# A change to a kernel

A Trainium2 kernel in raw Bass. Each change is traced through the code before it is run; then its result is given, and at the end why.

## The inputs

From the reference program:

~~~python
D_MODEL = 2048
BATCH = 1
SEQ = 128
DEPTH = 1
DEC_BATCH = 1
DEC_SEQ = 512
PAST_LEN = 256
GRID_W = 64
N_HEADS = 16
Q_LORA = 512
KV_LORA = 256
D_NOPE = 128
D_ROPE = 64
D_V = 128
ROPE_FREQS = D_ROPE // 4
ROPE_BASE = 10000.0
Q_BLOCK = 128
GM_WIDTH = 2048
GM_GROUPS = 8
GM_GC = GM_WIDTH // GM_GROUPS
CHUNK = 128
N_EXPERTS = 16
D_FF_EXPERT = D_MODEL // 2
EC_FACTOR = 2
IN_SPLITS = (Q_LORA, KV_LORA, D_ROPE, GM_WIDTH, GM_WIDTH, D_MODEL, D_MODEL)
IN_WIDTH = sum(IN_SPLITS)
EPS = 1e-6
kernel_name = "hybrid_mla_gmlp_ec_diffusion_step"
_drawn_inputs = setup_inputs
def setup_inputs(seed: int = 0) -> dict:
    key = jax.random.key(seed)
    ks = jax.random.split(key, 32)
    f = jnp.float32
    nrm = lambda k, shape, s: jax.random.normal(k, shape, f) * s
    L, D, H = DEPTH, D_MODEL, N_HEADS
    return {
        'x_prompt': nrm(ks[0], (BATCH, SEQ, D), 1.0),
        'x_sample': nrm(ks[1], (DEC_BATCH, DEC_SEQ, D), 1.0),
        'c': nrm(ks[2], (DEC_BATCH, D), 1.0),
        'cache_ckv': nrm(ks[3], (DEC_BATCH, L, PAST_LEN, KV_LORA), 1.0),
        'cache_krope': nrm(ks[4], (DEC_BATCH, L, PAST_LEN, D_ROPE), 1.0),
        'c_ctx': nrm(ks[5], (D,), 1.0),
        'g_attn': 1.0 + nrm(ks[6], (L, D), 0.02),
        'g_ffn': 1.0 + nrm(ks[7], (L, D), 0.02),
        'w_ada': nrm(ks[8], (L, D, 6 * D), 0.5 * D ** -0.5),
        'b_ada': nrm(ks[9], (L, 6 * D), 0.02),
        'w_in': nrm(ks[10], (L, D, IN_WIDTH), D ** -0.5),
        'g_qa': 1.0 + nrm(ks[11], (L, Q_LORA), 0.02),
        'w_qb': nrm(ks[12], (L, Q_LORA, H * (D_NOPE + D_ROPE)), Q_LORA ** -0.5),
        'g_kv': 1.0 + nrm(ks[13], (L, KV_LORA), 0.02),
        'w_uk': nrm(ks[14], (L, KV_LORA, H, D_NOPE), KV_LORA ** -0.5),
        'w_uv': nrm(ks[15], (L, KV_LORA, H, D_V), KV_LORA ** -0.5),
        'w_o_mla': nrm(ks[16], (L, H * D_V, D), (H * D_V) ** -0.5),
        'g_sgu': 1.0 + nrm(ks[17], (L, GM_WIDTH), 0.02),
        'w_s': nrm(ks[18], (L, GM_GROUPS, CHUNK, CHUNK), CHUNK ** -0.5),
        'b_s': 1.0 + nrm(ks[19], (L, GM_GROUPS, CHUNK), 0.02),
        'w_o_gm': nrm(ks[20], (L, GM_WIDTH, D), GM_WIDTH ** -0.5),
        'w_out': nrm(ks[21], (L, D, D), D ** -0.5),
        'w_router': nrm(ks[22], (L, D, N_EXPERTS), D ** -0.5),
        'w_e1': nrm(ks[23], (L, N_EXPERTS, D, D_FF_EXPERT), D ** -0.5),
        'w_e3': nrm(ks[24], (L, N_EXPERTS, D, D_FF_EXPERT), D ** -0.5),
        'w_e2': nrm(ks[25], (L, N_EXPERTS, D_FF_EXPERT, D), D_FF_EXPERT ** -0.5),
        'g_final': 1.0 + nrm(ks[26], (D,), 0.02),
    }
def setup_inputs(seed=0):
    import zlib
    import numpy as np
    out = dict(_drawn_inputs(seed))
    spreads = {}
    factors = {'cache_ckv': 8.0,
     'cache_krope': 8.0,
     'g_attn': 2.893,
     'g_ffn': 8.0,
     'g_qa': 8.0,
     'w_qb': 2.703,
     'g_kv': 2.708,
     'w_uk': 3.105,
     'g_sgu': 8.0,
     'b_s': 8.0,
     'g_final': 2.896}
    for name, (base, spread) in spreads.items():
        noise = np.random.default_rng([zlib.crc32(name.encode()), seed]).standard_normal(out[name].shape)
        drawn = base * np.exp(spread * noise) if base else spread * noise
        out[name] = __import__('jax').numpy.asarray(drawn.astype(out[name].dtype))
    for name, factor in factors.items():
        out[name] = (out[name] * factor).astype(out[name].dtype)
    return out
~~~

## The kernel

This version passes the check below. Parts that the changes do not touch are left out, as marked.

~~~python
from contextlib import ExitStack
import numpy as np
import concourse.bass as bass
from concourse import mybir
ALU = mybir.AluOpType
ACT = mybir.ActivationFunctionType
AX = mybir.AxisListType
F32 = mybir.dt.float32
F32R = mybir.dt.float32r
U32 = mybir.dt.uint32
P = 128
D = 2048
KT = D // P
N_CTX, N_LAT = 128, 512
N_TOK = N_CTX + N_LAT
TT = N_TOK // P
# ... lines 17 to 24 left out
EXPERTS, D_FF = 16, D // 2
CAP_LAT, CAP_CTX = 2 * N_LAT // EXPERTS, 2 * N_CTX // EXPERTS
SLOTS = CAP_LAT + CAP_CTX
NC = 512
KG = 4
# ... lines 30 to 46 left out
    def new(self, name, shape, dtype):
        size = 4 * int(np.prod(shape[1:]))
        t = self.nc.alloc_sbuf_tensor_at(name, list(shape), dtype, offset=self.at)
        self.at += (size + 31) // 32 * 32
        assert self.at <= SBUF_TO, (name, self.at)
        return t
# ... lines 53 to 55 left out
    def sem(name):
        made.append(nc.alloc_semaphore(name))
        return made[-1]
# ... lines 59 to 81 left out
def dense_piece(pe, st, n, g, wslot, W, x_hi, x_lo, acc, acc_ready, acc_free, evacuated, width=NC):
# ... lines 83 to 99 left out
def phase_front(nc, M, I, W, O):
    m = Map(nc, M.phase_at)
    hT_at = m.at
    M.hT_hi = m.new("hT_hi", [P, KT, N_TOK], F32R)
    M.hT_lo = m.new("hT_lo", [P, KT, N_TOK], F32R)
    M.hT_end = m.at
# ... lines 106 to 115 left out
    M.qk_at = m.at
# ... lines 117 to 133 left out
    M.qaT_hi, M.qaT_lo = (m.new(f"qaT_{h}", [P, KG, N_TOK], F32R) for h in ("hi", "lo"))
    m.at = kr_at
    M.krT_hi, M.krT_lo = (m.new(f"krT_{h}", [P, N_KEY], F32R) for h in ("hi", "lo"))
# ... lines 137 to 142 left out
    M.wv_at = m.at = kr_at + 2 * 4 * N_KEY
# ... lines 144 to 151 left out
    st = m.new("x_stats", [P, 4, TT], F32)
# ... lines 153 to 159 left out
    M.hw_raw = [part.new(f"hw_raw{n}", [P, split_width(n) + (0 if n else 2 * HW_V)], F32) for n in range(2)]
    M.hw_hi, M.hw_lo = (part.new(f"hw_{h}", [P, 2, HW_K + HW_N + HW_R], F32R) for h in ("hi", "lo"))
    first = Map(nc, M.phase_at)
    M.third_v = [first.new(f"v_{h}2", [P, KEYT, D_V], F32R) for h in ("hi", "lo")]
    M.ckvT_hi, M.ckvT_lo = (first.new(f"ckvT_{h}", [P, 2, N_KEY], F32R) for h in ("hi", "lo"))
    M.rope_table = Map(nc, W.hi_at + 8 * PIECE).new("rope_cols_sb", [P, 2, N_TOK], F32)
    M.hw_in, M.kv_in, M.tab_in = [M.pool_sem("hw_in0"), M.pool_sem("hw_in1")], M.pool_sem("kv_in"), M.pool_sem("tab_in")
    N_CH = 2 + 4 * D // NC
# ... lines 168 to 174 left out
    with ExitStack() as ctx:
        sem = phase_semaphores(ctx, nc, M)
        ps = [ctx.enter_context(nc.psum_tensor(f"i_ps{b}", [P, NC], F32)) for b in range(8)]
# ... lines 178 to 196 left out
        M.front_stored = [(st_sem[t], 16 * n_stores(N_CH)) for t in range(TT)] + [(mod_out, 64 * BLOCKS)]
# ... lines 198 to 261 left out
        def _(pool):
# ... lines 263 to 270 left out
            def mod_store(b):
                pool.wait_ge(b_row, b + 1)
                for j in range(4):
                    c0 = 2 * D + b * D + j * NC
# ... lines 275 to 644 left out
        def _(pe):
# ... lines 646 to 653 left out
            def ada(g, q):
# ... lines 655 to 658 left out
                for i in range(2):
                    k = 2 * q + i
                    for j in range(4):
                        c0 = i * 4 * 2 * P + j * 2 * P
# ... lines 663 to 787 left out
def phase_heads(nc, M, I, W):
# ... lines 789 to 801 left out
    M.x_raw_at = M.phase_at + 4 * (2 * KT + KG) * N_TOK
    M.x_raw = Map(nc, M.x_raw_at).new("xT_raw", [P, 2, KG, N_TOK], F32)
    M.proj_w_in, M.proj_x_in = [M.pool_sem(f"proj_w_in{b}") for b in range(4)], [M.pool_sem(f"proj_x_in{b}") for b in range(2)]
    M.x_hi, M.x_lo = (Map(nc, M.phase_at + 4 * h * KT * N_TOK).new(f"xT_{name}", [P, KT, N_TOK], F32R) for h, name in enumerate(("hi", "lo")))
    M.first_w_lo = Map(nc, M.phase_at + 4 * 2 * KT * N_TOK).new("w_first_lo", [P, PIECE], F32R)
# ... lines 807 to 821 left out
    with ExitStack() as ctx:
        sem = phase_semaphores(ctx, nc, M)
        pair = [ctx.enter_context(nc.psum_tensor(f"h_ps{b}", [P, 2, NC], F32)) for b in range(4)]
# ... lines 825 to 832 left out
        M.o_out = o_out
# ... lines 834 to 855 left out
        def own(n):
# ... lines 857 to 995 left out
        def _(dve):
# ... lines 997 to 1009 left out
            def rotate(j):
# ... lines 1011 to 1016 left out
                dve.tensor_tensor(dst[:, toks], pair[1][:, j % 2, 0:N_TOK // 2], table[:, 0, toks], ALU.mult).then_inc(rot_part, 1)
                for c in range(4):
                    dve.tensor_tensor(rot_sin[bass.ts(c, H), :], pair[1][bass.ts(c ^ 1, H), j % 2, 0:N_TOK // 2],
                                      table[bass.ts(c ^ 1, H), 1, toks], ALU.mult).then_inc(rot_part, 1)
                dve.wait_ge(rot_part, 5 * j + 5)
                dve.tensor_tensor(dst[:, toks], dst[:, toks], rot_sin[:], ALU.add).then_inc(rot_sum, 1)
            def evac_qr(n):
                dve.wait_ge(e_hi, 4 * n + 2 if n else 3)
                lo(qr[n % 2][own(n + 1), :], rot[n // 2 % 2][own(n), :], qr[n % 2][own(n), :]).then_inc(e_lo, 1)
# ... lines 1026 to 1035 left out
            def top(a, u):
                dve.wait_ge(s_done, tile(a, u))
                n_mx = (LT + 1) * a + u + 2
                if u == 0:
                    dve.tensor_reduce(red[:, 0, 1:2], ctx_scores(a), AX.X, ALU.max).then_inc(mx_ok, 1)
                dve.tensor_reduce(red[:, 0, cols(u)], lat_scores(a, u), AX.XY, ALU.max).then_inc(mx_ok, 1)
                dve.wait_ge(mx_ok, n_mx)
                both = slice(0, 2) if u == 0 else cols(u)
                dve.tensor_scalar(red[:, 1, both], red[:, 0, both], -SM_SCALE, None, ALU.mult).then_inc(neg_ok, 1)
            def divide(a, u):
                dve.wait_ge(exp_ok, tile(a, u))
                both = slice(0, 2) if u == 0 else cols(u)
                dve.reciprocal(red[:, 3, both], red[:, 2, both]).then_inc(inv_ok, 1)
# ... lines 1049 to 1051 left out
                dve.tensor_scalar(prob[u % 2][:], prob[u % 2][:], red[:, 3, cols(u)], None, ALU.mult).then_inc(p_ok, 1)
# ... lines 1053 to 1256 left out
def phase_projects(nc, M, I, W):
# ... lines 1258 to 1269 left out
    w_rp = m.new("w_router_by_row", [P, KT, EXPERTS], F32)
    shift_c = m.new("shift2_cols", [P, 2, KT], F32)
    ones = m.new("ones", [P, P], F32)
    M.shift_logit = m.new("shift_logit", [P, 2, EXPERTS], F32)
    M.squares = m.new("x_squares", [P, D // NC, TT], F32)
    M.logitT = m.new("logitT", [P, N_TOK], F32)
    M.part_sum = m.new("part_sum", [P, EXPERTS], F32)
    res_tmp, junk, xg_T, g_row = (more[:, t, :] for t in range(4))
    shift_w = junk.rearrange("p (k r e) -> p k r e", k=KT, r=2)
    first_xg = Map(nc, M.x_raw_at).new("xg_first", [P, 2, TT, NC], F32)
    third_xg = Map(nc, W.hi_at + 8 * PIECE).new("xg_third", [P, 4, NC], F32)
# ... lines 1281 to 1284 left out
    M.xg = [[wide(first_xg[:, i, t, :]) for t in range(TT)] for i in range(2)]
    M.xg.append([wide(third_xg[:, t, :] if t < 4 else more[:, t, :]) for t in range(TT)])
    M.xg.append([wide(last_xg[:, t, :]) for t in range(TT)])
    N_CH = D // NC
    GM, MLA, OUT = range(3)
    XT = {GM: M.obT, MLA: M.oaT, OUT: M.mT}
    WT = {GM: I["w_o_gm"], MLA: I["w_o_mla"], OUT: I["w_out"]}
    PER = KG * N_CH
    N_PIECES = 3 * PER
    M.ew_landed = [M.pool_sem(f"ew_landed{n}") for n in range(8)]
    with ExitStack() as ctx:
        new = phase_semaphores(ctx, nc, M)
        sem = lambda n: new(f"proj_{n}")
        ps = [ctx.enter_context(nc.psum_tensor(f"p_ps{b}", [P, NC], F32)) for b in range(8)]
# ... lines 1299 to 1306 left out
        gain_in, gain_ok, xg_ok, sq_ok = M.pool_sem("proj_gain_in"), sem("gain2_ok"), sem("xg_ok"), sem("sq_ok")
        xg_tr, xg_ev, logit, logit_sum = sem("xg_tr"), sem("xg_ev"), sem("logit"), sem("logit_sum")
        shift_mul, shift_sum, shift_ok = sem("shift_mul"), sem("shift_sum"), sem("shift_ok")
        part_zero, part_ok = sem("part_sum_zero"), sem("part_sum_ok")
        M.xn_stored, M.h2_stored = stored, [M.pool_sem(f"proj_h2_stored{i}") for i in range(D // NC)]
# ... lines 1312 to 1317 stand in the diff
            if t < TT - 1:
                engine.wait_ge(acc_ready, (TT - 1) * chunk(s, i) + t + 1)
# ... lines 1320 to 1327 left out
        def _(sp):
# ... lines 1329 to 1331 left out
            def load_x(s, g):
# ... lines 1333 to 1337 left out
                if s == OUT:
# ... lines 1339 to 1344 left out
            for n in range(KG, N_PIECES):
                load_w(n)
                s, r = n // PER, n % PER
                if s == MLA and r == KG:
                    sp.dma_start(w_r[:, :, 0:EXPERTS], I["w_router"][0].rearrange("(k p) n -> p k n", p=P)).then_inc(w_r_in, 16)
# ... lines 1350 to 1355 left out
                if s == MLA and r in (PER - 5, PER - 1):
                    load_x(OUT, (r - PER + 5) // 4)
# ... lines 1358 to 1365 left out
        def _(pool):
            tile = lambda ap, t, i, c0=0: ap[bass.ts(t, P), c0 + i * NC:c0 + (i + 1) * NC]
            def load(s, i, t):
                if s == OUT:
# ... lines 1370 to 1374 left out
            def load_gate(i):
                for r in range(2):
                    pool.dma_start(gate[:, r, :], M.mod[r:r + 1, 2 * D + i * NC:2 * D + (i + 1) * NC].to_broadcast((P, NC))).then_inc(gate_in, 16)
            def load_gain(i):
# ... lines 1379 to 1384 stand in the diff
            for t in range(TT - 1):
                load(GM, 0, t)
            pool.memset(M.part_sum[:], 0.0).then_inc(part_zero, 1)
            pool.wait_ge(part_zero, 1)
            for j in range(4):
                pool.tensor_copy(M.part_sum[32 * j:32 * j + EXPERTS, :], M.ident[32 * j:32 * j + EXPERTS, 32 * j:32 * j + EXPERTS]).then_inc(part_ok, 1)
            for c in range(3 * N_CH):
                s, i = c // N_CH, c % N_CH
                for t in range(TT):
# ... lines 1394 to 1397 left out
                        pool.dma_start(M.mT.rearrange("(j p) n -> p j n", p=P)[:, i * KG:(i + 1) * KG, bass.ts(t, P)],
                                       turned[:, n % 2]).then_inc(turn_out[n % 2], 16)
# ... lines 1400 to 1405 stand in the diff
                    load_gain(0)
                if s == OUT and i < N_CH - 1:
                    load_gate(i + 1)
                    pool.wait_ge(xg_ok, TT * i + TT)
                    load_gain(i + 1)
                for t in range(TT):
                    if c + 1 < 3 * N_CH:
                        if s == OUT:
                            pool.wait_ge(sq_ok, TT * i + t + 1)
                        if s == MLA and i == 0:
                            pool.wait_ge(stored[t], 16 * N_CH)
# ... lines 1417 to 1426 stand in the diff
                act.wait_ge(w_in[n % 4], 16 * (n // 4 + 1))
                if n >= 2:
# ... lines 1429 to 1437 left out
            def back(i):
                for t in range(TT):
# ... lines 1440 to 1443 left out
                    act.activation(turned[:, n % 2], ps[5 + n % 2][:].rearrange("p (j n) -> p j n", j=KG), ACT.Copy).then_inc(tr_ev, 1)
            def last_hi():
                wait_free_group(act, OUT, KG - 1)
                for t in range(TT):
                    n = TT * (N_CH - 1) + t
                    act.wait_ge(tr, n + 1)
                    act.activation(x_hi[:, KT - KG:KT, bass.ts(t, P)], ps[5 + n % 2][:].rearrange("p (j n) -> p j n", j=KG), ACT.Copy).then_inc(x_h, 1)
            def square(i, t):
                act.wait_ge(res, TT * chunk(OUT, i) + t + 1)
# ... lines 1453 to 1456 left out
                act.activation(junk, side[:, t, :], ACT.Square, accum_out=M.squares[:, i, t:t + 1]).then_inc(sq_ok, 1)
            def xg_turned(i, t):
                n = TT * i + t
                act.wait_ge(xg_tr, n + 1)
                if i < N_CH - 1:
                    if n:
                        act.wait_ge(logit, n)
                    dst, src = wide(xg_T), ps[5]
                else:
                    dst, src = by_j(last_T, t), ps[t]
                act.activation(dst, wide(src[:]), ACT.Copy).then_inc(xg_ev, 1)
# ... lines 1468 to 1471 left out
            for n in range(KG, N_PIECES):
# ... lines 1473 to 1489 left out
                if s == OUT and r > KG and r % KG == 3:
# ... lines 1491 to 1497 left out
        def _(dve):
            sub = lambda out, src, hi: dve.tensor_tensor(out, src, hi.bitcast(F32), ALU.subtract)
# ... lines 1500 to 1505 left out
            def last_lo():
                for t in range(TT):
                    dve.wait_ge(x_h, 3 * KG - 2 + t + 1)
                    sub(x_lo[:, KT - KG:KT, bass.ts(t, P)], ps[5 + (TT * (N_CH - 1) + t) % 2][:].rearrange("p (j n) -> p j n", j=KG),
                        x_hi[:, KT - KG:KT, bass.ts(t, P)]).then_inc(x_l, 1)
            def gains(i):
                dve.wait_ge(gain_in, 48 * (i + 1))
                for r in range(2):
                    dve.scalar_tensor_tensor(gain[:, r, :], gain[:, r, :], 1.0, g_row, ALU.add, ALU.mult).then_inc(gain_ok, 1)
            def gained(i, t):
                dve.wait_ge(gain_ok, 2 * i + 2)
                dve.wait_ge(res, TT * chunk(OUT, i) + t + 1)
                if i == 0 and t == 0:
                    dve.wait_ge(x_l, x_at(OUT, 2) + 1)
# ... lines 1520 to 1522 left out
                dve.tensor_tensor(M.xg[i][t], wide(side[:, t, :]), wide(gain[:, min(t, 1), :]), ALU.mult).then_inc(xg_ok, 1)
            def shift_products():
                dve.wait_ge(tr, TT * N_CH)
                dve.wait_ge(w_r_in, 32)
                dve.wait_ge(shift_in, 32)
# ... lines 1528 to 1533 stand in the diff
                    dve.wait_ge(logit_sum, 2 * i)
                for a, b, src in ((0, P, ps[6][:, 0:P]), (P, N_TOK, ps[7][:])):
                    if i:
                        ins = dve.tensor_tensor(M.logitT[:, a:b], M.logitT[:, a:b], src, ALU.add)
                    else:
                        ins = dve.tensor_copy(M.logitT[:, a:b], src)
                    ins.then_inc(logit_sum, 1)
            def combine(s, i):
                c = chunk(s, i)
                if s == OUT:
                    dve.wait_ge(gate_in, 32 * (i + 1))
                for t in range(TT):
                    wait_acc(dve, s, i, t)
                    dve.wait_ge(side_in[t], 16 * (c + 1 if s == GM else 2 * c + 2 - N_CH if s == MLA else c + 1 + N_CH))
                    if s == OUT:
                        if i + t:
                            dve.wait_ge(res, TT * c + t)
                        dve.tensor_tensor(res_tmp, ps[t][:], gate[:, min(t, 1), :], ALU.mult).then_inc(acc_free, 1)
                        dve.wait_ge(acc_free, TT * c + t + 1)
# ... lines 1553 to 1558 stand in the diff
                        dve.tensor_tensor(more[:, t, :], side[:, t, :], more[:, t, :], ALU.add).then_inc(res, 1)
                    else:
                        dve.tensor_tensor(side[:, t, :], ps[t][:], side[:, t, :], ALU.mult).then_inc(acc_free, 1)
# ... lines 1562 to 1568 left out
            for n in range(KG, N_PIECES):
                weights(n)
                s, r = n // PER, n % PER
                if s < OUT and r == PER - 2:
                    x_part(s + 1, 0)
                if s < OUT and r == PER - 1:
                    x_part(s + 1, 1)
                if s == OUT and r > KG and r % KG == 0:
                    logit_added(r // KG - 2)
                if r % KG == 0:
                    combine((n - 1) // PER, ((n - 1) % PER) // KG)
                if s == OUT and r > KG and r % KG == 1:
# ... lines 1581 to 1586 left out
                if s == OUT and r == 2:
                    last_lo()
                if s == OUT and r == 3:
                    shift_products()
                if s == OUT and r == KG:
                    dve.wait_ge(shift_sum, 1)
                    dve.tensor_copy(M.shift_logit[:].rearrange("p r e -> p (r e)"), ps[7][:, 0:2 * EXPERTS]).then_inc(shift_ok, 1)
                if s == OUT and r % KG == 3:
# ... lines 1595 to 1602 stand in the diff
                s, i, g = n // PER, (n % PER) // KG, n % KG
                c = chunk(s, i)
                if t == 0:
                    pe.wait_ge(w_split, n + 1)
                    if i == 0 and n:
                        pe.wait_ge(x_l, x_at(s, g) + 1 if (s, g) != (OUT, KG - 1) else 3 * KG - 1 + TT)
                if g == 0 and c:
                    pe.wait_ge(acc_free, TT * (c - 1) + t + 1)
                for j in range(KG):
                    k = KG * g + j
                    w_lo = W.lo[:, n % 2, :] if n else M.first_w_lo[:]
                    ins = product(pe, ps[t][:], x_hi[:, k, bass.ts(t, P)], x_lo[:, k, bass.ts(t, P)],
# ... lines 1615 to 1619 left out
            def turn(i, t):
# ... lines 1621 to 1629 left out
                for j in range(KG):
                    ins = pe.transpose(ps[5 + n % 2][:, bass.ts(j, P)], more[:, t, bass.ts(j, P)], M.ident[:])
                ins.then_inc(tr, 1)
            def turn_xg(i, t):
                n = TT * i + t
                pe.wait_ge(xg_ok, n + 1)
                if i < N_CH - 1:
                    if n:
                        pe.wait_ge(xg_ev, n)
                    out = ps[5]
                else:
                    out = ps[t]
                for j in range(KG):
                    ins = pe.transpose(out[:, bass.ts(j, P)], M.xg[i][t][:, j, :], M.ident[:])
                ins.then_inc(xg_tr, 1)
            def route(i, t):
                pe.wait_ge(xg_ev, TT * i + t + 1)
                if i and t < 2:
# ... lines 1648 to 1659 stand in the diff
                for k in range(KT):
                    ins = pe.matmul(ps[7][:, 0:2 * EXPERTS], ones[:], shift_w[:, k].rearrange("p r e -> p (r e)"), start=(k == 0), stop=(k == KT - 1))
                ins.then_inc(shift_sum, 1)
            for n in range(N_PIECES):
                c, g = n // KG, n % KG
                turning = g == 1 and chunk(MLA, 0) < c <= chunk(OUT, 0)
                i = c - 1 - chunk(OUT, 0)
                for t in range(TT):
# ... lines 1668 to 1670 left out
                    if i >= 0 and g == 2:
                        if t:
                            route(i, t - 1)
                        turn_xg(i, t)
                    if i >= 0 and g == 3 and t == 0:
                        route(i, TT - 1)
                    if n == N_PIECES - 1:
                        if t >= 1:
# ... lines 1679 to 1690 stand in the diff
    SEL = 3 * EXPERTS
    LEAD, NS, NW = 3, 8, 3
    X_END = 4 * KT * N_TOK
    m = Map(nc, M.phase_at)
    xg = m.new("xg", [SLOTS, D + 16], F32)
# ... lines 1696 to 1712 left out
    gates = m.new("gates", [SLOTS, EXPERTS], F32)
    rows = m.new("rows", [SLOTS, EXPERTS], U32)
# ... lines 1715 to 1717 left out
    st = m.new("r_stats", [P, 4, TT], F32)
    sm = m.new("r_softmax", [P, 4, TT], F32)
    logits = m.new("r_logits", [P, TT, EXPERTS], F32)
    aff = m.new("r_aff", [P, 2, SEL], F32)
# ... lines 1722 to 1729 left out
    own = m.new("r_from_first", [CAP_LAT, EXPERTS], F32)
    pick_f = m.new("r_picked", [CAP_LAT, EXPERTS], F32)
# ... lines 1732 to 1738 left out
    f_x = [[Map(nc, M.phase_at + at).new(f"f_x{b}{h}", [P, D // 2], F32) for h, at in enumerate(ats)] for b, ats in enumerate((
# ... lines 1740 to 1742 left out
    N_F = len(f_x)
    LAST = EXPERTS - 1
    stage = lambda slot: W.stage[:, slot, :] if slot < 4 else more_stage[slot - 4][:]
# ... lines 1746 to 1753 stand in the diff
        s = Stream(sem, "ew", NS, NW, M.ew_landed)
        gathered, scattered = M.pool_sem("gathered"), M.pool_sem("scattered")
        idx_g, idx_s, passed, y_free, gate_in = sem("idx_g"), sem("idx_s"), sem("e_passed"), sem("y_free"), sem("gate2_in")
# ... lines 1757 to 1764 stand in the diff
            *(sem(f"f_{n}") for n in ("sq", "sum", "var", "std", "inv", "ok", "rows")), M.pool_sem("last_out"))
        l_x, l_sq, l_sum, l_var, l_std, l_inv, l_ok, l_warm, l_half, l_raw = (sem(f"last_{n}") for n in ("x", "sq", "sum", "var", "std", "inv", "ok", "warm", "half", "raw"))
        clear_finished(nc, M)
# ... lines 1768 to 1771 left out
        def _(sp):
# ... lines 1773 to 1783 left out
            sp.dma_start(M.h2.rearrange("(t p) n -> p t n", p=P)[:, :, D:D + 16], inv_rows[:]).then_inc(inv_out, 16)
            for i in range(2):
                sp.wait_ge(M.h2_stored[i], 16 * TT)
            for a, b, r in ((0, CAP_LAT, 1), (CAP_LAT, SLOTS, 0)):
                sp.dma_start(shift[a:b, :], M.mod[r:r + 1, 3 * D:4 * D].to_broadcast((b - a, D))).then_inc(shift_in, 16)
# ... lines 1789 to 1793 left out
            for a, b, r in ((0, CAP_LAT, 1), (CAP_LAT, SLOTS, 0)):
                sp.dma_start(gate2[a:b, :], M.mod[r:r + 1, 5 * D:6 * D].to_broadcast((b - a, D))).then_inc(gate_in, 16)
# ... lines 1796 to 1798 left out
            with sp.Fori(0, EXPERTS - 2) as i:
# ... lines 1800 to 1804 left out
            sp.dma_start(g_final[:], I["g_final"].rearrange("(a n) -> a n", a=1).to_broadcast((P, D))).then_inc(g_in, 16)
# ... lines 1806 to 1810 left out
        def _(pool):
            pool.sem_inc(y_free, 1)
            pool.sem_inc(x_tr, 3)
            def gather(e):
# ... lines 1815 to 1817 left out
                pool_wait(pool, idx_g, e - 2, passed)
                pool.indirect_dma_start(out=xg[:], out_offset=None, in_=M.h2,
# ... lines 1820 to 1825 stand in the diff
                    pool.memset(cur_g[:], 0).then_inc(issued, 1)
            def columns_of(e):
# ... lines 1828 to 1830 left out
            def scatter(e):
                pool_wait(pool, y_ev, 2 * e + 3, passed)
                pool.indirect_dma_start(out=M.xn, out_offset=bass.IndirectOffsetOnAxis(ap=cur_s[:, 0:1], axis=0),
                                        in_=y[:], in_offset=None, compute_op=ALU.add).then_inc(scattered, 16)
                pool_wait(pool, scattered, 16 * e + 16, y_free)
            for i in range(D // NC):
                pool.wait_ge(M.h2_stored[i], 16 * TT)
# ... lines 1838 to 1844 stand in the diff
                columns_of(i)
                gather(i + 3)
# ... lines 1847 to 1857 left out
            pool.indirect_dma_start(out=xg[:, 0:D], out_offset=None, in_=M.xn,
# ... lines 1859 to 1873 left out
            pool.indirect_dma_start(out=O["y_prompt"][0], out_offset=bass.IndirectOffsetOnAxis(ap=rows_ctx[:, 0:1], axis=0),
                                    in_=xg[CAP_LAT:SLOTS, 0:D], in_offset=None).then_inc(last_out, 16)
            for t in range(1, TT):
                pool.wait_ge(f_out[t], 32)
            pool.indirect_dma_start(out=O["y_sample"][0], out_offset=bass.IndirectOffsetOnAxis(ap=rows_lat[:, 0:1], axis=0),
                                    in_=xg[0:CAP_LAT, 0:D], in_offset=None).then_inc(last_out, 16)
# ... lines 1880 to 1884 left out
        def turned_rows(e, g, hi):
            a, b = tiles_of(e, g)
            own = (xT2_hi, xT2_lo) if isinstance(e, int) and e == 1 else (xT_hi, xT_lo)
            return own[0 if hi else 1][:, a:b, :], turn_bank(e, g)[:, 0:(b - a) * SLOTS].rearrange("p (k n) -> p k n", n=SLOTS)
        @block.scalar
        def _(act):
# ... lines 1891 to 1919 left out
            act.wait_ge(var, 1)
            act.activation(st[:, 2, :], st[:, 1, :], ACT.Sqrt).then_inc(std, 1)
# ... lines 1922 to 1931 stand in the diff
                hi(j, j, None)
            act.wait_ge(picked, 3 * (CAP_LAT // 8) - 2)
            act.activation(val_r[:], val[:, ::-1], ACT.Copy).then_inc(backs, 1)
# ... lines 1935 to 1945 left out
            with act.Fori(0, EXPERTS - 2) as i:
# ... lines 1947 to 1951 left out
            def f_squares(t):
                act.wait_ge(f_in[t % N_F], 32 * (t // N_F + 1))
                for h in range(2):
                    if t + h:
                        act.wait_ge(f_sq, 2 * t + h)
                    else:
                        act.wait_ge(sil_ok, EXPERTS)
                    act.activation(pair[0][:], f_x[t % N_F][h][:].rearrange("p (c n) -> p c n", c=2), ACT.Square,
                                   accum_out=fst[:, h, t:t + 1]).then_inc(f_sq, 1)
# ... lines 1961 to 1963 left out
            def l_square(h):
# ... lines 1965 to 1969 left out
                act.activation(pair[0][0:SLOTS], xg[:, bass.ts(h, D // 2)].rearrange("p (c n) -> p c n", c=2), ACT.Square,
                               accum_out=rst[:, h:h + 1]).then_inc(l_sq, 1)
# ... lines 1972 to 1999 left out
        def _(dve):
# ... lines 2001 to 2010 left out
            def rows_scaled(e, g):
# ... lines 2012 to 2015 left out
                dve.scalar_tensor_tensor(xg[:, c], xg[:, c], xg[:, D:D + 1], shift[:, c], ALU.mult, ALU.add).then_inc(x_sc, 1)
            def hidden(e):
                dve.wait_ge(s.used, NW + N0 if isinstance(e, int) and e == 0 else NW + N0 + NP * (e - 1) + 2 * PB)
                dve.wait_ge(sil_ok, e + 1)
                dve.tensor_tensor(hid[:].rearrange("p (c n) -> p c n", c=2), pair[1][0:SLOTS, :, :],
                                  sil[:].rearrange("p (c n) -> p c n", c=2), ALU.mult).then_inc(hid_ok, 1)
# ... lines 2022 to 2025 left out
            def out(e, c, n_end):
# ... lines 2027 to 2031 left out
                dve.scalar_tensor_tensor(half(y), pair[2 + c][0:SLOTS, :, :], cur_gate[:], half(gate2), ALU.mult, ALU.mult).then_inc(y_ev, 1)
# ... lines 2033 to 2051 left out
            dve.memset(aff[:, 1, EXPERTS:2 * EXPERTS], -1.0).then_inc(aff_ok, 1)
            half = lambda i: M.squares[:, 2 * i:2 * i + 2, :]
            dve.tensor_tensor(half(0), half(0), half(1), ALU.add).then_inc(sum2, 1)
            dve.wait_ge(sum2, 1)
            dve.tensor_tensor(st[:, 0, :], M.squares[:, 0, :], M.squares[:, 1, :], ALU.add).then_inc(sum2, 1)
            dve.wait_ge(sum2, 2)
            dve.tensor_scalar(st[:, 1, :], st[:, 0, :], 1.0 / D, EPS, ALU.mult, ALU.add).then_inc(var, 1)
# ... lines 2059 to 2079 stand in the diff
            for r in range(ROUNDS):
                src = affT[:] if r else pair[2][0:SEL, 0, 0:2 * P]
                v8 = val[:, 8 * r:8 * r + 8]
                dve.max(v8, src).then_inc(picked, 1)
                n += 1
                dve.wait_ge(picked, n)
                dve.max_index(idx[:, 8 * r:8 * r + 8], v8, src).then_inc(picked, 1)
                n += 1
                if r < ROUNDS - 1:
                    dve.match_replace(affT[:], v8, src, -1.0).then_inc(picked, 1)
                    n += 1
                dve.wait_ge(picked, n)
            dve.tensor_copy(idx_r[:], idx[:, ::-1]).then_inc(backs, 1)
            dve.tensor_copy(idx_f[:], idx[:]).then_inc(picks, 1)
            dve.wait_ge(pick_tr, 2)
            lat, ctx, back = slice(0, EXPERTS), slice(EXPERTS, 2 * EXPERTS), slice(2 * EXPERTS, SEL)
            top_v, top_i = pair[3][0:CAP_LAT, 0, 0:SEL], pair[3][0:CAP_LAT, 1, 0:SEL]
            dve.tensor_copy(mine[:, 0, :], top_v).then_inc(picked, 1)
            dve.tensor_copy(mine[:, 1, :], top_i).then_inc(picked, 1)
            dve.wait_ge(pick_tr, 3)
            back_v, back_i = pair[2][0:CAP_LAT, 0, back], pair[2][0:CAP_LAT, 1, back]
            dve.wait_ge(picked, n + 2)
            dve.tensor_tensor(own[:], mine[:, 0, lat], back_v, ALU.is_ge).then_inc(picked, 1)
            dve.scalar_tensor_tensor(pick_f[:], mine[:, 1, lat], -float(N_LAT // 2), back_i, ALU.add, ALU.subtract).then_inc(picked, 1)
            dve.tensor_copy(rows[CAP_LAT:SLOTS, :], mine[0:CAP_CTX, 1, ctx]).then_inc(pick_ok, 1)
            dve.tensor_copy(gates[CAP_LAT:SLOTS, :], mine[0:CAP_CTX, 0, ctx]).then_inc(pick_ok, 1)
            dve.wait_ge(picked, n + 4)
            dve.tensor_tensor(pick_f[:], pick_f[:], own[:], ALU.mult).then_inc(picked, 1)
            dve.wait_ge(picked, n + 5)
            dve.scalar_tensor_tensor(rows[0:CAP_LAT, :], back_i, float(N_CTX + N_LAT // 2), pick_f[:], ALU.add, ALU.add).then_inc(pick_ok, 1)
            dve.tensor_tensor(gates[0:CAP_LAT, :], mine[:, 0, lat], back_v, ALU.max).then_inc(pick_ok, 1)
            dve.scalar_tensor_tensor(rows_lat[:], pair[2][0:CAP_LAT, 1, SEL - 1:SEL], float(N_LAT // 2), pick_f[:, EXPERTS - 1:EXPERTS], ALU.add, ALU.add).then_inc(rows_y_ok, 1)
            dve.tensor_copy(rows_ctx[:], mine[0:CAP_CTX, 1, 2 * EXPERTS - 1:2 * EXPERTS]).then_inc(rows_y_ok, 1)
# ... lines 2113 to 2134 left out
            def f_variance(t):
                dve.wait_ge(f_sq, 2 * t + 2)
                dve.tensor_tensor(fst[:, 2, t:t + 1], fst[:, 0, t:t + 1], fst[:, 1, t:t + 1], ALU.add).then_inc(f_sum, 1)
                dve.wait_ge(f_sum, t + 1)
                dve.tensor_scalar(fst[:, 2, t:t + 1], fst[:, 2, t:t + 1], 1.0 / D, EPS, ALU.mult, ALU.add).then_inc(f_var, 1)
            def f_normal(t):
                dve.wait_ge(f_std, t + 1)
                dve.reciprocal(fst[:, 4, t:t + 1], fst[:, 3, t:t + 1]).then_inc(f_inv, 1)
                dve.wait_ge(f_inv, t + 1)
                dve.wait_ge(g_in, 16)
                for h in range(2):
                    x = f_x[t % N_F][h][:]
                    dve.scalar_tensor_tensor(x, x, fst[:, 4, t:t + 1], g_final[:, bass.ts(h, D // 2)], ALU.mult, ALU.mult).then_inc(f_ok, 1)
            def l_add(h):
                dve.wait_ge(gathered, 16 * EXPERTS + 16)
                dve.wait_ge(y_ev, 2 * LAST + 2 + h)
                c = bass.ts(h, D // 2)
                dve.tensor_tensor(xg[:, c], xg[:, c], y[:, c], ALU.add).then_inc(l_x, 1)
            def last_hidden(c):
                if c == 0:
                    dve.wait_ge(l_half, 1)
                    dve.wait_ge(sil_ok, EXPERTS)
                else:
                    dve.wait_ge(s.used, NW + n0 + 3 * PB)
                dve.tensor_tensor(hid[:, bass.ts(c, NC)], pair[1][0:SLOTS, c, :], sil[:, bass.ts(c, NC)], ALU.mult).then_inc(hid_ok, 1)
# ... lines 2160 to 2189 left out
            dve.tensor_tensor(rst[:, 2:3], rst[:, 0:1], rst[:, 1:2], ALU.add).then_inc(l_sum, 1)
            dve.wait_ge(l_sum, 1)
            dve.tensor_scalar(rst[:, 2:3], rst[:, 2:3], 1.0 / D, EPS, ALU.mult, ALU.add).then_inc(l_var, 1)
            dve.wait_ge(l_std, 1)
            dve.reciprocal(rst[:, 4:5], rst[:, 3:4]).then_inc(l_inv, 1)
            dve.wait_ge(l_inv, 1)
            for h in range(2):
                c = bass.ts(h, D // 2)
                dve.scalar_tensor_tensor(xg[:, c], xg[:, c], rst[:, 4:5], g_final[0:SLOTS, c], ALU.mult, ALU.mult).then_inc(l_ok, 1)
        @block.tensor
        def _(pe):
# ... lines 2201 to 2259 left out
            def body(i, turned=(xT_hi, xT_lo), rows=True):
# ... lines 2261 to 2268 left out
                for c in range(2):
                    for q in range(PB // 2):
                        j = 2 * PB + 4 * c + q
                        down(i, n0 + j, c, q, (N0 + j) % NW)
                        if j == 16 and rows:
                            turn_rows(i + 2, 0)
# ... lines 2275 to 2285 stand in the diff
            pe.wait_ge(picks, 1)
            pe.transpose(pair[3][0:CAP_LAT, 1, 0:SEL], idx_f[:], M.ident[0:SEL, 0:SEL]).then_inc(pick_tr, 1)
            pe.wait_ge(backs, 2)
            pe.transpose(pair[2][0:CAP_LAT, 0, 0:SEL], val_r[:], M.ident[0:SEL, 0:SEL])
            pe.transpose(pair[2][0:CAP_LAT, 1, 0:SEL], idx_r[:], M.ident[0:SEL, 0:SEL]).then_inc(pick_tr, 1)
# ... lines 2291 to 2305 left out
            with pe.Fori(1, EXPERTS - 2) as i:
# ... lines 2307 to 2352 left out
def build(nc, I, O, phases=99):
    outer = ExitStack()
    M, W = Names(), Names()
    M.finished = []
    M.pool_sem = lambda name: outer.enter_context(nc.semaphore(name))
    keep = Map(nc, SBUF_FROM)
    M.ident = keep.new("ident", [P, P], F32)
    M.c_st = keep.new("c_st", [P, KT, 32], F32)
# ... lines 2361 to 2366 left out
    M.phase_at = keep.at
    dram = lambda name, shape: nc.dram_tensor(name, shape, F32, kind="Internal").ap()
    M.mod = dram("mod", [2, 6 * D])
    M.acts = dram("acts", [N_TOK, 4 * D])
    M.oaT = dram("oaT", [D, N_TOK])
    M.ma = dram("ma", [N_TOK, D])
    M.mT = dram("mT", [D, N_TOK])
    M.xn = dram("xn", [N_TOK, D])
    M.h2 = dram("h2", [N_TOK, D + 16])
    M.obT = dram("obT", [D, N_TOK])
    rounded = lambda name, shape: nc.dram_tensor(name, shape, F32R, kind="Internal").ap()
    M.qaT_hi_d, M.qaT_lo_d = (rounded(f"qaT_{h}_d", [TT, P, KG * P]) for h in ("hi", "lo"))
    M.kvT_hi_d, M.kvT_lo_d = (rounded(f"kvT_{h}_d", [P, 3, N_KEY]) for h in ("hi", "lo"))
# ... lines 2380 to 2398 left out
def front_inputs(c, c_ctx, g_attn, w_ada, b_ada):
# ... lines 2400 to 2403 left out
    by_tile = lambda v: np.repeat(v.reshape(KG, 2, 2, P).transpose(3, 0, 2, 1)[..., None], 2, -1).reshape(P, 2 * KT)
# ... lines 2405 to 2424 left out
def kernel(**inputs):
# ... lines 2426 to 2431 left out
    own = {n: np.asarray(inputs[n]) for n in ("w_qb", "w_uk", "w_uv")}
# ... lines 2433 to 2447 left out
~~~

## The check

Each version is built for the chip and then run in the instruction-level simulator with its race detector on. The run must end, and the outputs must be finite and agree with the reference within bounds. A version can fail by a data race, a semaphore race, a deadlock, NaN or inf, wrong values, a read of memory that it has not written, or a refusal by the build. The simulator fills memory that was never written with NaN and refuses most reads of bytes that still belong to an earlier tile.

## Change 1, to the kernel above

~~~diff
--- before.py
+++ after.py
@@ -1312,6 +1312,7 @@
         clear_finished(nc, M)
         block = ctx.enter_context(nc.Block(no_gpsimd_drain=True))
         stage = lambda n: W.stage[:, n % 4, :]
+        L_BANK = (6, 7, 5, 6, 7)
         def chunk(s, i):
             return N_CH * s + i
         def wait_acc(engine, s, i, t):
@@ -1379,6 +1380,9 @@
                 for r in range(2):
                     pool.dma_start(gain[:, r, :], M.mod[r:r + 1, 4 * D + i * NC:4 * D + (i + 1) * NC].to_broadcast((P, NC))).then_inc(gain_in, 16)
                 pool.dma_start(g_row, I["g_ffn"][:, bass.ts(i, NC)].to_broadcast((P, NC))).then_inc(gain_in, 16)
+            def store_row(i, t):
+                pool.wait_ge(xg_ok, TT * i + t + 1)
+                pool.dma_start(M.h2[bass.ts(t, P), bass.ts(i, NC)].rearrange("p (j n) -> p j n", j=KG), M.xg[i][t]).then_inc(M.h2_stored[i], 16)
             pool.memset(ones[:], 1.0).then_inc(ones_ok, 1)
             load(GM, 0, TT - 1)
             pool.wait_ge(w_used, 1)
@@ -1400,6 +1404,8 @@
                     elif s != MLA:
                         dst = M.ma if s == GM else M.xn
                         pool.dma_start(tile(dst, t, i), side[:, t, :]).then_inc(stored[t], 16)
+                    if s == OUT and i == N_CH - 1:
+                        store_row(i, t)
                 if s == MLA and i == N_CH - 1:
                     load_gate(0)
                     pool.wait_ge(tr, TT * N_CH)
@@ -1417,10 +1423,9 @@
                         if s != MLA:
                             pool.wait_ge(stored[t], 16 * (c + 1 if s == GM else c + 1 - N_CH))
                         load((c + 1) // N_CH, (c + 1) % N_CH, t)
-                if s == OUT:
+                if s == OUT and i < N_CH - 1:
                     for t in range(TT):
-                        pool.wait_ge(xg_ok, TT * i + t + 1)
-                        pool.dma_start(M.h2[bass.ts(t, P), bass.ts(i, NC)].rearrange("p (j n) -> p j n", j=KG), M.xg[i][t]).then_inc(M.h2_stored[i], 16)
+                        store_row(i, t)
         @block.scalar
         def _(act):
             def weights(n):
@@ -1528,6 +1533,11 @@
                 for r in range(2):
                     dve.tensor_tensor(shift_w[:, :, r, :], w_rp[:], shift_c[:, r, :].rearrange("p (k e) -> p k e", e=1).to_broadcast((P, KT, EXPERTS)),
                                       ALU.mult).then_inc(shift_mul, 1)
+            def last_added(t):
+                dve.wait_ge(logit, TT * (N_CH - 1) + t + 1)
+                if t == 0:
+                    dve.wait_ge(logit_sum, 2 * N_CH - 2)
+                dve.tensor_tensor(M.logitT[:, bass.ts(t, P)], M.logitT[:, bass.ts(t, P)], ps[L_BANK[t]][:, 0:P], ALU.add).then_inc(logit_sum, 1)
             def logit_added(i):
                 dve.wait_ge(logit, TT * i + TT)
                 if i:
@@ -1553,6 +1563,8 @@
                         dve.tensor_tensor(side[:, t, :], side[:, t, :], res_tmp, ALU.add).then_inc(res, 1)
                         if i == N_CH - 1:
                             gained(i, t)
+                            if t in (2, 3):
+                                last_added(t - 2)
                     elif s == MLA:
                         dve.tensor_tensor(side[:, t, :], ps[t][:], side[:, t, :], ALU.mult).then_inc(acc_free, 1)
                         dve.wait_ge(acc_free, TT * c + t + 1)
@@ -1595,8 +1607,8 @@
                     gains(r // KG)
             logit_added(N_CH - 2)
             combine(OUT, N_CH - 1)
-            logit_added(N_CH - 1)
-            dve.wait_ge(logit_sum, 2 * N_CH)
+            for t in range(2, TT):
+                last_added(t)
         @block.tensor
         def _(pe):
             def dense(n, t):
@@ -1648,12 +1660,20 @@
                     pe.wait_ge(logit_sum, 2 * i - 1 + t)
                 if i == 0 and t < 2:
                     pe.wait_ge(shift_ok, 1)
+                if i == N_CH - 1 and t > 2:
+                    pe.wait_ge(logit_sum, 2 * N_CH - 2 + t - 2)
                 x = wide(xg_T) if i < N_CH - 1 else by_j(last_T, t)
                 for j in range(KG):
                     own = slice(32 * j, 32 * j + 32)
-                    out = ps[7][own, bass.ts(t - 1, P)] if t else ps[6][own, 0:P]
+                    out = ps[L_BANK[t]][own, 0:P] if i == N_CH - 1 else ps[7][own, bass.ts(t - 1, P)] if t else ps[6][own, 0:P]
                     ins = pe.matmul(out, w_r[:, KG * i + j, :], x[:, j, :], start=True, stop=True, skip_group_check=True)
                 ins.then_inc(logit, 1)
+            def logits_turned(t):
+                if t == 0:
+                    pe.wait_ge(part_ok, 4)
+                    pe.wait_ge(xg_ev, TT * (N_CH - 1) + 1)
+                pe.wait_ge(logit_sum, 2 * N_CH - 2 + t + 1)
+                pe.matmul(ps[0][:, bass.ts(t, EXPERTS)], M.logitT[:, bass.ts(t, P)], M.part_sum[:], start=True, stop=True)
             def sum_shift():
                 pe.wait_ge(shift_mul, 2)
                 pe.wait_ge(ones_ok, 1)
@@ -1679,12 +1699,17 @@
                             turn_xg(N_CH - 1, t - 1)
                         if t >= 2:
                             route(N_CH - 1, t - 2)
+                        if t >= 4:
+                            logits_turned(t - 4)
                 if c == chunk(OUT, 0) and g == 3:
                     sum_shift()
+            route(N_CH - 1, TT - 2)
+            logits_turned(1)
             turn_xg(N_CH - 1, TT - 1)
-            pe.wait_ge(part_ok, 4)
-            route(N_CH - 1, TT - 2)
+            logits_turned(2)
+            logits_turned(3)
             route(N_CH - 1, TT - 1)
+            logits_turned(4)
 def phase_experts(nc, M, I, W, O):
     PB, NP = 8, 24
     N0 = 2 * PB
@@ -1746,8 +1771,6 @@
     TXG = ((0, 6), (6, 12), (12, 16))
     TXG0 = ((0, 4), (4, 10), (10, 16))
     tiles_of = lambda e, g: (TXG0 if isinstance(e, int) and e == 0 else TXG)[g]
-    place = lambda t: (0, EXPERTS) if t == 0 else ((t - 1) % 2, 2 * EXPERTS * ((t - 1) // 2))
-    ORDER = (1, 3, 0, 2, 4)
     with ExitStack() as ctx:
         sem = phase_semaphores(ctx, nc, M)
         pair = [ctx.enter_context(nc.psum_tensor(f"e_ps{b}", [P, 2, NC], F32)) for b in range(4)]
@@ -1757,8 +1780,8 @@
         x_tr, x_hi, x_lo, sil_ok, hid_ok, h_tr, h_hi, h_lo, y_ev = (
             sem(f"e_{n}") for n in ("x_tr", "x_hi", "x_lo", "sil_ok", "hid_ok", "h_tr", "h_hi", "h_lo", "y_ev"))
         sum2, var, std, inv, warm = (sem(f"r_{n}") for n in ("sum2", "var", "std", "inv", "warm"))
-        log_tr, log_ok, top, neg, ex, ex_inv, aff_ok, aff_tr, backs, picked, picks, pick_tr, pick_ok = (
-            sem(f"r_{n}") for n in ("log_tr", "log_ok", "top", "neg", "ex", "ex_inv", "aff_ok", "aff_tr", "backs", "picked", "picks", "pick_tr", "pick_ok"))
+        log_ok, top, neg, ex, ex_inv, aff_ok, aff_tr, backs, picked, picks, pick_tr, pick_ok = (
+            sem(f"r_{n}") for n in ("log_ok", "top", "neg", "ex", "ex_inv", "aff_ok", "aff_tr", "backs", "picked", "picks", "pick_tr", "pick_ok"))
         shift_in, x_sc, inv_out, issued = sem("r_shift_in"), sem("e_x_scaled"), M.pool_sem("r_inv_out"), sem("r_issued")
         f_in, f_out, g_in = [M.pool_sem(f"f_in{b}") for b in range(N_F)], [M.pool_sem(f"f_out{b}") for b in range(N_F)], sem("f_g_in")
         f_sq, f_sum, f_var, f_std, f_inv, f_ok, rows_y_ok, last_out = (
@@ -1820,6 +1843,7 @@
                                         in_offset=bass.IndirectOffsetOnAxis(ap=cur_g[:, 0:1], axis=0)).then_inc(gathered, 16)
             def gather_first(e):
                 pool_wait(pool, x_tr, 3 * e + 3, passed)
+                pool.wait_ge(pick_ok, 4 if e else 3)
                 pool.indirect_dma_start(out=xg[:], out_offset=None, in_=M.h2,
                                         in_offset=bass.IndirectOffsetOnAxis(ap=rows[:, e:e + 1], axis=0)).then_inc(gathered, 16)
                 if e == 0:
@@ -1838,7 +1862,6 @@
             pool.wait_ge(inv_out, 16)
             for t in range(TT):
                 pool.wait_ge(M.xn_stored[t], 16 * 2 * (D // NC))
-            pool.wait_ge(pick_ok, 4)
             for e in range(3):
                 gather_first(e)
             with pool.Fori(0, EXPERTS - 3) as i:
@@ -1922,10 +1945,7 @@
             act.activation(sm[:, 2, 0:1], M.ident[:, 0:1], ACT.Exp).then_inc(warm, 1)
             act.wait_ge(warm, 1)
             act.wait_ge(neg, 1)
-            for t in ORDER:
-                i, c0 = place(t)
-                act.activation(aff[:, i, c0:c0 + EXPERTS], logits[:, t, :], ACT.Exp, bias=sm[:, 1, t:t + 1],
-                               accum_out=sm[:, 2, t:t + 1]).then_inc(ex, 1)
+            act.activation(logits[:], logits[:], ACT.Exp).then_inc(ex, 1)
             for j in range(LEAD):
                 if j == 2:
                     act.wait_ge(M.h2_stored[2], 16 * TT)
@@ -2059,21 +2079,26 @@
             dve.wait_ge(std, 1)
             dve.reciprocal(st[:, 3, :], st[:, 2, :]).then_inc(inv, 1)
             dve.wait_ge(inv, 1)
-            dve.wait_ge(log_tr, 1)
             for t in range(TT):
-                dve.scalar_tensor_tensor(logits[:, t, :], pair[1][:, 0, bass.ts(t, EXPERTS)], st[:, 3, t:t + 1], M.shift_logit[:, min(t, 1), :],
+                dve.scalar_tensor_tensor(logits[:, t, :], pair[0][:, 0, bass.ts(t, EXPERTS)], st[:, 3, t:t + 1], M.shift_logit[:, min(t, 1), :],
                                          ALU.mult, ALU.add).then_inc(log_ok, 1)
             dve.wait_ge(log_ok, TT)
             dve.tensor_reduce(sm[:, 0, :], logits[:], AX.X, ALU.max).then_inc(top, 1)
             dve.wait_ge(top, 1)
-            dve.tensor_scalar(sm[:, 1, :], sm[:, 0, :], -1.0, None, ALU.mult).then_inc(neg, 1)
+            by_tile = lambda c: c.rearrange("p (t e) -> p t e", e=1).to_broadcast((P, TT, EXPERTS))
+            dve.tensor_tensor(logits[:], logits[:], by_tile(sm[:, 0, :]), ALU.subtract).then_inc(neg, 1)
             dve.tensor_copy(inv_rows[:], st[:, 3, :].rearrange("p (t n) -> p t n", n=1).to_broadcast((P, TT, 16))).then_inc(inv, 1)
-            for n, t in enumerate(ORDER):
-                i, c0 = place(t)
-                dve.wait_ge(ex, n + 1)
-                dve.reciprocal(sm[:, 3, t:t + 1], sm[:, 2, t:t + 1]).then_inc(ex_inv, 1)
-                dve.wait_ge(ex_inv, n + 1)
-                dve.tensor_scalar(aff[:, i, c0:c0 + EXPERTS], aff[:, i, c0:c0 + EXPERTS], sm[:, 3, t:t + 1], None, ALU.mult).then_inc(aff_ok, 1)
+            dve.wait_ge(ex, 1)
+            dve.tensor_reduce(sm[:, 2, :], logits[:], AX.X, ALU.add).then_inc(ex_inv, 1)
+            dve.wait_ge(ex_inv, 1)
+            dve.reciprocal(sm[:, 3, :], sm[:, 2, :]).then_inc(ex_inv, 1)
+            dve.wait_ge(ex_inv, 2)
+            lat_aff = aff[:].rearrange("p i (c e) -> p c i e", e=EXPERTS)
+            in_order = lambda x: x.rearrange("p (c i) e -> p c i e", i=2)
+            for c in range(2):
+                dve.tensor_tensor(lat_aff[:, 2 * c], in_order(logits[:, 1:TT, :])[:, c], in_order(by_tile(sm[:, 3, :])[:, 1:TT, :])[:, c], ALU.mult).then_inc(aff_ok, 1)
+                if c == 0:
+                    dve.tensor_tensor(aff[:, 0, EXPERTS:2 * EXPERTS], logits[:, 0, :], by_tile(sm[:, 3, :])[:, 0, :], ALU.mult)
             dve.wait_ge(aff_tr, 2)
             ROUNDS = CAP_LAT // 8
             n = 0
@@ -2275,11 +2300,8 @@
                             turn_rows(i + 2, 1)
                         if j == 20 and rows:
                             turn_rows(i + 2, 2)
-            for t in range(TT):
-                ins = pe.matmul(pair[1][:, 0, bass.ts(t, EXPERTS)], M.logitT[:, bass.ts(t, P)], M.part_sum[:], start=True, stop=True)
-            ins.then_inc(log_tr, 1)
             for i in range(2):
-                pe.wait_ge(aff_ok, 4 + 2 * i)
+                pe.wait_ge(aff_ok, 3)
                 pe.transpose(pair[2][0:SEL, 0, bass.ts(i, P)], aff[:, i, :], M.ident[:]).then_inc(aff_tr, 1)
             pe.wait_ge(picked, 3 * (CAP_LAT // 8) - 2)
             pe.transpose(pair[3][0:CAP_LAT, 0, 0:SEL], val[:], M.ident[0:SEL, 0:SEL]).then_inc(pick_tr, 1)
~~~

### Trace

1. The hunks, in order.
- `L_BANK = (6, 7, 5, 6, 7)`: PSUM bank per token tile for the last chunk.
- `store_row(i, t)`: the `M.h2` store as a helper; `xg_ok`, `h2_stored[i]`.
- It is called inside the first `t` loop for `i == N_CH - 1`; the old loop keeps `i < 3`.
- `last_added(t)`: DVE adds `ps[L_BANK[t]][:, 0:P]` into `M.logitT`; `logit`, `logit_sum`.
- `combine` calls it at `t` = 2, 3; the tail replaces `logit_added(3)` and the final `logit_sum` wait with `last_added(2..4)`.
- `route`: new `logit_sum` wait, output bank from `L_BANK`; `logits_turned(t)` writes `ps[0]` columns `16t:16t+16`.
- PE tail reordered; the `part_ok` wait moves.
- Experts: `place`, `ORDER`, `log_tr` removed.
- The `pick_ok` wait moves into `gather_first`: 3 for `e == 0`, else 4.
- One `Exp` over `logits`; DVE reads `pair[0]`, subtracts the max, sums, scales into `aff`.
- PE logit matmuls removed; the `aff_ok` wait becomes 3.

2. Counts. `TT` = 5, `N_CH` = 4. `logit` reaches 15 after chunks 0 to 2, and `route(3, t)` brings it to 16 + t. `logit_added(0..2)` bring `logit_sum` to 6. The DVE tail runs `last_added` as: `t` = 0, 1 inside `combine`, then 0... the loop `range(2, TT)` gives 2, 3, 4. Each tile is added once, and `last_added(t)` brings `logit_sum` to 7 + t.

3. Do PE and DVE deadlock in the last piece? PE at `t` = 1 runs `turn_xg(3, 0)` (`xg_ok` ≥ 16, from `gained(3, 0)`). At `t` = 2 it runs `turn_xg(3, 1)`, `route(3, 0)`; at 3, `turn_xg(3, 2)`, `route(3, 1)`; at 4, `turn_xg(3, 3)`, `route(3, 2)`, `logits_turned(0)` (needs 7). DVE at `t` = 2 waits `logit` ≥ 16, which needs only `gained(3, 0)`, `gained(3, 1)` and ACT's copy. At `t` = 3 it waits 17, which needs `gained(3, 2)`, already issued. Tail: `route(3, 3)` needs 7, `logits_turned(1)` needs 8, both from inside `combine`. `turn_xg(3, 4)` needs `xg_ok` ≥ 20, issued before `last_added(2)`. `logits_turned(2)` needs 9 (`logit` 18, done), `(3)` needs 10 (`logit` 19, done), `route(3, 4)` needs 8, `logits_turned(4)` needs 11 (`logit` 20). Every wait is met by something earlier in the other stream.

4. Bank reuse in `route(3, t)`. For `t` = 0, 1 the kept wait `logit_sum >= 2 * i - 1 + t` gives 5 and 6, the two reads of `ps[6]`, `ps[7]` by `logit_added(2)`. For `t` = 2, bank 5 was last read by `xg_turned(2, 4)` (`xg_ev` 15); `route` waits `xg_ev` ≥ 18. For `t` = 3 the new wait is 7, `last_added(0)` on bank 6; for `t` = 4 it is 8, `last_added(1)` on bank 7. While DVE reads bank 5 or 6, PE writes banks 0, 4, 6 or 7, never the bank being read. All four quadrants of columns 0:128 are written with `start=True` before each read.

5. `ps[0]` in `logits_turned`. Its last reader is `xg_turned(3, 0)`, the 16th `xg_ev`; the wait is `TT * 3 + 1` = 16. Each matmul is a single group, and the Trainium skill, PSUM — Partial Sum Buffer, states that a first matmul clears bits, not data, so earlier columns survive. `part_ok` ≥ 4 covers `M.part_sum`; `logit_sum` ≥ 7 + t covers the `logitT` columns. `last_added(0)` waits 6 for the same-engine read.

6. The moved read. `pair[0]` is `e_ps0`, a new tensor of the experts phase, and `ps[0]` is `p_ps0`. In allocation order `pair[0][:, 0, :]` is bank 0, columns 0:80 as written. Nothing writes those bytes under the name `e_ps0` before DVE reads them, and `logits_turned(4)` carries no increment. Ordering rests on the end of the `nc.Block`, unprinted; the passing code read `M.logitT` across that boundary after an explicit DVE wait, now removed. Whether the simulator refuses this read of another tensor's PSUM bytes is not decided by the printed lines; it stays an open risk. Later writers of `pair[0]` (expert matmuls) need gathered rows, hence `pick_ok`, far after `log_ok`.

7. `store_row(3, t)` on Pool waits `xg_ok` ≥ 16 + t, given by `gained(3, t)`. No Pool work that DVE needs follows, as `c + 1 < 3 * N_CH` is false for `c` = 11. `h2_stored[3]` still totals 80.

8. Softmax chain. `top` orders the reduce before the subtract; `neg` orders `Exp`; `ex`, `ex_inv` 1 and 2 order sum, reciprocal and scale. `act.wait_ge(warm, 1)` orders the warm-up write of `sm[:, 2, 0:1]` before `ex`, so before the sum. All SBUF inputs start at partition 0. Placement: `in_order` gives tile `1 + 2c + i` to `aff[:, i, 32c:32c+16]`; old `place(t)` gave row `(t-1) % 2`, column `32 * ((t-1)//2)`. They match, and tile 0 goes to `aff[:, 0, 16:32]` as before.

9. `aff_ok`. The old second wait was 6 = one `memset` plus five scales, consistent with the printed `memset`. New total: memset 1, `c` = 0 gives 2, `c` = 1 gives 3. The context multiply has no increment but sits before the `c` = 1 instruction on DVE, whose increment PE waits for. The Trainium skill, PSUM — Partial Sum Buffer, gives the Vector queue as strict FIFO; the threshold is the full total. This is a minor risk.

10. `gather_first(0)` now waits `pick_ok` ≥ 3. The four increments, in DVE order: `rows[CAP_LAT:SLOTS]` (1), `gates[CAP_LAT:SLOTS]` (2), `rows[0:CAP_LAT]` (3), `gates[0:CAP_LAT]` (4). The gather reads `rows[:, 0:1]`, written by increments 1 and 3. Could the fourth stand in for the third? All four come from one engine's FIFO queue; waits `picked` ≥ n + 4 and n + 5 lie between increments 2 and 3, and increments 3 and 4 are adjacent instructions. The passing code relies on the same kind of partial threshold with `f_sq` and `acc_free`, and here one engine alone increments, so 3 is reached by the `rows` write. `pool.memset(cur_g[:], 0)` after it touches neither `rows` nor `gates`; `gather_first(1)` waits 4. The order against `pool_wait(pool, x_tr, 3, passed)` is harmless because Pool adds 3 to `x_tr` itself.

11. Weighing. No printed line gives a certain fault: counts, banks and placement agree. The riskiest access is DVE's read of `pair[0][:, 0, bass.ts(t, EXPERTS)]`, bytes written only under the name `p_ps0` in the previous phase, with no semaphore on the last matmul. Step 6 found no writer under the new name before the first read, and the simulator refuses reads of bytes that belong to an earlier tile; this would be met on every schedule, at the first `scalar_tensor_tensor` into `logits`. Next rank a race report on that same read, then the uncounted context multiply. The forecast is a refused read of another tile's data, with a pass as the main alternative.

Verdict before the run: it reads memory that it has not written, or goes out of bounds (chance of passing: 42 in 100).

### Result

The version read memory that it had not written, or went out of bounds.

~~~text
RuntimeError: Attempt to read data for psum tensor e_ps0 (id: 21) accessed memory that's potentially conflicting with
  - p_ps0 (line 1298, 
~~~

## Trying a fix

Step 6 left this open. The refused read is the experts' DVE read through `e_ps0`, that is `pair[0]`; its bytes still belong to `p_ps0` (line 1298), where `logits_turned` wrote them. The message is cut after that line. The repair needs a handover in SBUF, ordered after the last matmul.

~~~diff
--- before.py
+++ after.py
@@ -1610,4 +1610,7 @@
             for t in range(2, TT):
                 last_added(t)
+            dve.wait_ge(logit, TT * N_CH + 1)
+            dve.tensor_copy(M.logitT[:, 0:TT * EXPERTS], ps[0][:, 0:TT * EXPERTS]).then_inc(logit_sum, 1)
+            dve.wait_ge(logit_sum, 2 * N_CH - 2 + TT + 1)
         @block.tensor
         def _(pe):
@@ -1674,5 +1677,7 @@
                     pe.wait_ge(xg_ev, TT * (N_CH - 1) + 1)
                 pe.wait_ge(logit_sum, 2 * N_CH - 2 + t + 1)
-                pe.matmul(ps[0][:, bass.ts(t, EXPERTS)], M.logitT[:, bass.ts(t, P)], M.part_sum[:], start=True, stop=True)
+                ins = pe.matmul(ps[0][:, bass.ts(t, EXPERTS)], M.logitT[:, bass.ts(t, P)], M.part_sum[:], start=True, stop=True)
+                if t == TT - 1:
+                    ins.then_inc(logit, 1)
             def sum_shift():
                 pe.wait_ge(shift_mul, 2)
@@ -2081,5 +2086,5 @@
             dve.wait_ge(inv, 1)
             for t in range(TT):
-                dve.scalar_tensor_tensor(logits[:, t, :], pair[0][:, 0, bass.ts(t, EXPERTS)], st[:, 3, t:t + 1], M.shift_logit[:, min(t, 1), :],
+                dve.scalar_tensor_tensor(logits[:, t, :], M.logitT[:, bass.ts(t, EXPERTS)], st[:, 3, t:t + 1], M.shift_logit[:, min(t, 1), :],
                                          ALU.mult, ALU.add).then_inc(log_ok, 1)
             dve.wait_ge(log_ok, TT)
~~~

The copy reads `ps[0]` under its own name. `logit` reaches 21 only after all five turned matmuls have read `M.logitT`, so overwriting its first 80 columns is ordered; `logit_sum` then ends at 12, and DVE waits for it. No space is added. The main risks are a left-out experts tile that overlaps `M.logitT`, though the passing kernel read that tensor there, and a second fault in the softmax or `pick_ok` part, which the refused read hid. Chance of passing: 80 in 100.

The patched version passed the check.

The run confirms that the handover through `M.logitT` passes; the patched version was not run on a chip. The patch cures the fault: the copy reads `ps[0]` under its own name, after `logit` reaches 21. It gives up only the direct PSUM read of the logits. The softmax and `pick_ok` hunks passed along with it, and no run tested them alone. That the overwritten columns are safe from left-out experts tiles was a guess.

## Why change 1 failed

The rule comes from the check: bytes that still belong to an earlier tile may as a rule not be read through a new allocation over the same bank. The kernel before the change kept to it, since its logit matmuls wrote `pair[1]` inside the experts phase and DVE waited on `log_tr` before reading it.

The Trainium skill, PSUM — Partial Sum Buffer, states that PSUM data persists within a process. A chip would therefore likely read the right logits if the phase boundary drains PE. That boundary is unprinted and the chip case is not run.

The trace in hindsight. The forecast was right. Step 6 held the deciding point, and the message settles the doubt left open there.

Step 4 is false in "PE writes banks 0, 4, 6 or 7": `turn_xg(3, 2)` can write bank 2 while `last_added(0)` reads bank 6, which is no collision.

Step 6 assumed allocation order for bank 0, which fits the message, and leaned on the unprinted block end. The uncounted context multiply of step 9 and the `pick_ok` wait of 3 in step 10 remain in the patched version, which passed; that settles nothing about the chip.

To carry over. When a change moves a PSUM producer into an earlier phase, check that the later read goes through the tensor that was written, not through a new allocation over the same bank, and that the read is ordered after the last matmul has completed, for instance by an increment on that matmul.
